# A change to a kernel

A Trainium2 kernel in raw Bass. Each change is traced through the code before it is run; then its result is given, and at the end why.

## The inputs

From the reference program:

~~~python
D_MODEL = 1024
BATCH = 1
SEQ = 512
DEPTH = 1
DEC_BATCH = 8
DEC_SEQ = 1
PAST_LEN = 4096
PAGE_SIZE = 128
D_CONV = D_MODEL
CONV_K = 31
GLA_HEADS = 4
GLA_DK = D_MODEL // 2
GLA_DV = D_MODEL
GLA_HK = GLA_DK // GLA_HEADS
GLA_HV = GLA_DV // GLA_HEADS
GLA_RANK = 16
GLA_TAU = 16.0
GLA_CHUNK = 64
D_FF = ((8 * D_MODEL // 3 + 255) // 256) * 256
N_ADA = 9
EPS = 1e-6
IN_SPLITS = (D_CONV, D_CONV, GLA_DK, GLA_DK, GLA_DV, GLA_DV, GLA_RANK, D_MODEL, D_MODEL)
N_IN = sum(IN_SPLITS)
kernel_name = 'hybrid_conformer_gla_decoder_step'
_drawn_inputs = setup_inputs
def setup_inputs(seed: int = 0) -> dict:
    key = jax.random.key(seed)
    ks = jax.random.split(key, 40)
    def nrm(k, shape, scale):
        return jax.random.normal(k, shape, dtype=jnp.float32) * scale
    def gain(k, shape):
        return 1.0 + nrm(k, shape, 0.02)
    L = DEPTH
    return {
        'x_prompt': nrm(ks[0], (BATCH, SEQ, D_MODEL), 1.0),
        'x_sample': nrm(ks[1], (DEC_BATCH, DEC_SEQ, D_MODEL), 1.0),
        'c_prompt': nrm(ks[2], (BATCH, D_MODEL), 1.0),
        'c_sample': nrm(ks[3], (DEC_BATCH, D_MODEL), 1.0),
        'state_conv': nrm(ks[4], (L, DEC_BATCH, CONV_K - 1, D_CONV), 0.5),
        'state_gla': nrm(ks[5], (L, DEC_BATCH, GLA_HEADS, GLA_HK, GLA_HV), 0.5),
        'w_ada': nrm(ks[6], (L, D_MODEL, N_ADA * D_MODEL), 0.5 * D_MODEL ** -0.5),
        'b_ada': nrm(ks[7], (L, N_ADA * D_MODEL), 0.01),
        'norm_ffn1': gain(ks[8], (L, D_MODEL)),
        'ffn1_gate': nrm(ks[9], (L, D_MODEL, D_FF), D_MODEL ** -0.5),
        'ffn1_up': nrm(ks[10], (L, D_MODEL, D_FF), D_MODEL ** -0.5),
        'ffn1_down': nrm(ks[11], (L, D_FF, D_MODEL), D_FF ** -0.5),
        'norm_mix': gain(ks[12], (L, D_MODEL)),
        'w_in': nrm(ks[13], (L, D_MODEL, N_IN), D_MODEL ** -0.5),
        'conv_w': nrm(ks[14], (L, CONV_K, D_CONV), CONV_K ** -0.5),
        'conv_b': nrm(ks[15], (L, D_CONV), 0.02),
        'conv_ln_g': gain(ks[16], (L, D_CONV)),
        'conv_ln_b': nrm(ks[17], (L, D_CONV), 0.02),
        'w_conv_out': nrm(ks[18], (L, D_CONV, D_MODEL), D_CONV ** -0.5),
        'w_alpha': nrm(ks[19], (L, GLA_RANK, GLA_DK), GLA_RANK ** -0.5),
        'b_alpha': nrm(ks[20], (L, GLA_DK), 0.1),
        'gla_norm': gain(ks[21], (L, GLA_DV)),
        'w_gla_out': nrm(ks[22], (L, GLA_DV, D_MODEL), GLA_DV ** -0.5),
        'w_out': nrm(ks[23], (L, D_MODEL, D_MODEL), D_MODEL ** -0.5),
        'norm_ffn2': gain(ks[24], (L, D_MODEL)),
        'ffn2_gate': nrm(ks[25], (L, D_MODEL, D_FF), D_MODEL ** -0.5),
        'ffn2_up': nrm(ks[26], (L, D_MODEL, D_FF), D_MODEL ** -0.5),
        'ffn2_down': nrm(ks[27], (L, D_FF, D_MODEL), D_FF ** -0.5),
        'norm_final': gain(ks[28], (D_MODEL,)),
        'w_ada_final': nrm(ks[29], (D_MODEL, 2 * D_MODEL), 0.5 * D_MODEL ** -0.5),
        'b_ada_final': nrm(ks[30], (2 * D_MODEL,), 0.01),
    }
def setup_inputs(seed=0):
    import zlib
    import numpy as np
    out = dict(_drawn_inputs(seed))
    spreads = {}
    factors = {'norm_ffn1': 8.0,
     'conv_b': 8.0,
     'conv_ln_g': 64.0,
     'conv_ln_b': 64.0,
     'gla_norm': 64.0,
     'norm_ffn2': 22.698,
     'norm_final': 7.582,
     'b_ada_final': 4.214}
    for name, (base, spread) in spreads.items():
        noise = np.random.default_rng([zlib.crc32(name.encode()), seed]).standard_normal(out[name].shape)
        drawn = base * np.exp(spread * noise) if base else spread * noise
        out[name] = __import__('jax').numpy.asarray(drawn.astype(out[name].dtype))
    for name, factor in factors.items():
        out[name] = (out[name] * factor).astype(out[name].dtype)
    return out
~~~

## The kernel

This version passes the check below. Parts that the changes do not touch are left out, as marked.

~~~python
from contextlib import ExitStack
import numpy as np
import concourse.bass as bass
from concourse import mybir
F32 = mybir.dt.float32
F32R = mybir.dt.float32r
BF16 = mybir.dt.bfloat16
U16 = mybir.dt.uint16
ALU = mybir.AluOpType
ACT = mybir.ActivationFunctionType
AX_X = mybir.AxisListType.X
P = 128
D = 1024
KT = D // P
NP = 512
NS = 8
N = NP + NS
HALF = N // 2
FF = 2816
TAPS = 31
HEADS = 4
DK = 128
DV = 256
RANK = 16
CH = 128
NC = NP // CH
LEVELS = [64, 32, 16, 8, 4, 2, 1]
EPS = 1e-6
# ... lines 29 to 32 left out
VECS = ["norm_ffn1", "norm_mix", "norm_ffn2", "norm_final", "conv_b", "conv_ln_g", "conv_ln_b",
        "gla_norm", "b_alpha"]
VROW = {name: 8 * j for j, name in enumerate(VECS)}
NVEC = 8 * 8 + 4
# ... lines 37 to 39 left out
LN_EXP, SILU, SIGMOID, EXP_TANH = "natural_log_exp_and_others", "silu_and_others", "sigmoid_and_others", "exp_and_others"
CONSTS = 32
CONSTS_START = 3
CONSTS_SMALL = 9
NADA = 88
CG = 32
(SH1, SC1, GT1, SH2, SC2, GT2, SH3, SC3, GT3, SHF, SCF) = range(11)
class Lin:
    def __init__(self, base, per=0, i=None):
        self.base, self.per, self.i = base, per, i
    def __add__(self, k):
        return Lin(self.base + k, self.per, self.i)
    def half(self):
        return Lin(self.base // 2, self.per // 2, self.i)
    def value(self, mul=1, add=0):
        v = self.base * mul + add
        return v if self.i is None else self.i * (self.per * mul) + v
class Chain:
    def __init__(self, eng, sem):
        self.eng, self.sem, self.n = eng, sem, Lin(0)
# ... lines 60 to 68 left out
    def wait(self, back=0):
        self.eng.wait_ge(self.sem, self.n.value(add=-back))
    def link(self, ins):
        self.mark(ins)
        self.wait()
# ... lines 74 to 78 left out
ADA0 = 8
# ... lines 80 to 92 left out
def decoder_step(nc, a, o):
    at, UNITS = plan()
    A = {k: v for k, v in a.items()}
    with ExitStack() as ctx:
        def sb(name, shape, dt=F32):
            return ctx.enter_context(nc.sbuf_tensor(name, shape, dt))
# ... lines 99 to 106 left out
        def sem(name):
            return ctx.enter_context(nc.semaphore(name))
# ... lines 109 to 114 left out
        BF = 2 * KT * N
# ... lines 116 to 127 left out
        work = sb("work", [P, BF])
# ... lines 129 to 143 left out
        xtok, convs, vtok, ytok, o_lo = overlay(
            ("xtok", [P, 4, D], F32), ("convs", [P, 2 * D + KT * NS * TAPS], F32),
            ("vtok", [P, NC, D], F32), ("ytok", [P, 4, D], F32), ("o_lo", [P, KT, N], F32R))
        rows, o_hi, u = overlay(("rows", [P, 2 * D + 4 * P], F32), ("o_hi", [P, KT, N], F32R),
                                ("u", [P, KT, UP], F32))
        raw_a, d = overlay(("raw_a", [P, 2, KT, 256], F32), ("d", [P, KT, N], F32))
        lb = sb("lb", [P, HEADS, N])
        rows_a = lb[:, 0:2, 0:256]
        sg = sb("sg", [P, 4, N])
        mod = sb("mod", [P, NADA, 10])
        vt = sb("vt", [P, NVEC + NADA])
        cw = sb("cw", [P, TAPS * KT])
        masks = sb("masks", [P, len(LEVELS) + 1, P], BF16)
        ident = sb("ident", [P, P])
        ones = sb("ones", [P, P])
        sel = sb("sel", [P, 10])
        eps = sb("eps", [P, 1])
        c_f = sb("c_f", [P, KT, CG])
# ... lines 162 to 167 stand in the diff
        x_rows_d = nc.dram_tensor("x_rows_d", [NS, 4 * N], F32, kind="Internal").ap()
        ysrow = d[0:NS, 0:2, :].rearrange("p a n -> p (a n)")[:, 0:D]
        crow = rows[0:9, 0:D]
        xsrow = rows[0:NS, D:2 * D]
# ... lines 172 to 177 stand in the diff
            slot = m.base % 2
            loads = (m + (-ADA0 - slot)).half() + (ADA0 + 5) // 6 + 1
            return raw_a[:, slot], s_araw[slot], loads.value(16)
        def first_slot(i):
            slot = i % 6
            return raw_a[:, slot] if slot < 2 else raw_w[:, slot - 2], s_araw[slot], 16 * (i // 6 + 1)
        pu = [ctx.enter_context(nc.psum_tensor(f"pu{p}", [P, 2, 512], F32)) for p in range(2)]
        pg = ctx.enter_context(nc.psum_tensor("pg", [P, 4, 512], F32))
        gates_d = nc.dram_tensor("gates_d", [3, KT, P, N], F32, kind="Internal").ap()
        def sems(**names):
            return {k: sem(v) for k, v in names.items()}
        s_raw = [sem("raw0_loaded"), sem("raw1_loaded")]
        s_free = sem("raw_slabs_found_free")
# ... lines 191 to 197 stand in the diff
        s_ad = sem("ada_rows_in_psum")
        s_ar, s_at, s_mod = sem("ada_rows_ready"), sem("ada_rows_transposed"), sem("modulation_ready")
        s_sq, s_sqf, s_ss = sem("square_ready"), sem("square_added"), sem("sums_in_psum")
        s_root, s_rstd, s_xn = sem("root_ready"), sem("rstd_ready"), sem("x_times_rstd")
# ... lines 202 to 234 left out
        def flat(v):
            return v.rearrange("p o n -> p (o n)")
# ... lines 237 to 241 left out
        def _(sp):
            def cols(w, c, k=KT, r0=0):
                v = w[r0:r0 + k * P, :].rearrange("(k p) n -> p k n", p=P)
                return v[:, :, bass.ds(c if isinstance(c, int) else sp.snap(c), 256)]
            def load(n, slot, src, k=KT):
                if n.i is not None or n.base >= 4:
# ... lines 248 to 253 stand in the diff
                load(n, 0, cols(w, c, k, r0), k)
                w2, c2 = c2 if c2 is not None else (w, c + 256)
                load(n + 2, 1, cols(w2, c2, k, r0), k)
            def ffn(which):
                wg, wu, wd = (A[f"ffn{which}_{w}"][0] for w in ("gate", "up", "down"))
                for g in range(3):
                    r0 = sum(GROUPS[:g]) * P
                    n0 = at[f"up{which}_{g}"]
                    for i, k in bodies(sp, GROUPS[g] // 2, n0 == 0):
                        c = r0 if i is None else i * 256 + (r0 + 256 * k)
                        pair(Lin(n0 + 4 * k, 4, i), wg, c, (wu, c))
                    with sp.Fori(0, 2) as i:
                        pair(Lin(at[f"down{which}_{g}"], 4, i), wd, i * 512, k=GROUPS[g], r0=r0)
            sp.dma_start(xsrow, A["x_sample"].rearrange("b t d -> (b t) d")).then_inc(s_ld["xs"], 16)
            for name in VECS:
                v = A[name] if name == "norm_final" else A[name][0]
                r = v.shape[0] // P
                sp.dma_start(vrow[VROW[name]:VROW[name] + r, :], v.rearrange("(r n) -> r n", n=P)
# ... lines 272 to 281 stand in the diff
            pair(Lin(at["alr"]), w_in, W_IN["a"], (w_in, W_IN["a"]))
            for name, w, c in (("qk", w_in, W_IN["q"]), ("v", w_in, W_IN["v"])):
                with sp.Fori(0, 2) as i:
                    pair(Lin(at[name], 4, i), w, i * 512 + c)
            with sp.Fori(0, 2) as i:
                for j, g in enumerate(("r", "gc", "gg")):
                    pair(Lin(at["gates"] + 4 * j, 12, i), w_in, i * 512 + W_IN[g])
            for name, w in (("yconv", "w_conv_out"), ("ygla", "w_gla_out"), ("out", "w_out")):
                with sp.Fori(0, 2) as i:
# ... lines 291 to 293 left out
            for a, b in ((0, 4), (4, 6), (6, 8)):
                sp.wait_ge(s_ye, b)
                sp.dma_start(yp[:, :, a * P:b * P], ytok[:, :, a * P:b * P]).then_inc(s_fin, 16)
            sp.wait_ge(s_yse, 1)
            sp.dma_start(o["y_sample"].rearrange("b t d -> (b t) d"), ysrow).then_inc(s_fin, 16)
            sp.wait_ge(s_fin, 64)
        @block.gpsimd
        def _(pool):
# ... lines 302 to 311 left out
                pool.dma_start(dst, v[:, :, FIRST[i] * 256:FIRST[i] * 256 + 256]).then_inc(s_loaded, 16)
            nc.gpsimd.memset(ident[:], 0.0).then_inc(s_const, 1)
            nc.gpsimd.memset(ones[:], 1.0).then_inc(s_const, 1)
# ... lines 315 to 320 stand in the diff
                pool.wait_ge(s_const, CONSTS_START + 1 + j)
                nc.gpsimd.affine_select(out=sel[:], in_=sel[:], compare_op=ALU.not_equal, fill=1.0,
                                        base=-CG * j, pattern=[[-1, 10]], channel_multiplier=1).then_inc(s_const, 1)
            nc.gpsimd.memset(eps[:], EPS).then_inc(s_const, 1)
            for i in range(1, 8):
                first_load(i)
            nc.gpsimd.memset(masks[:], 0.0).then_inc(s_const, 1)
            n = CONSTS_SMALL + 1
            pool.wait_ge(s_const, n)
            for l, h in enumerate(LEVELS):
                v = masks[:, l, :].rearrange("p (b e t) -> p b e t", e=2, t=h)
                nc.gpsimd.memset(v[:, :, 1, :], 1.0).then_inc(s_const, 1)
                n += 1
                for base, step in ((0, 1), (h - 1, -1)):
                    pool.wait_ge(s_const, n)
                    nc.gpsimd.affine_select(out=v, in_=v, compare_op=ALU.is_ge, fill=0.0, base=base,
                                            pattern=[[-step * 2 * h, P // (2 * h)], [0, 2], [0, h]],
                                            channel_multiplier=step).then_inc(s_const, 1)
                    n += 1
            nc.gpsimd.affine_select(out=masks[:, 7, :], in_=masks[:, 7, :], compare_op=ALU.not_equal,
                                    fill=1.0, base=0, pattern=[[-1, P]], channel_multiplier=1
                                    ).then_inc(s_const, 1)
            assert n + 1 == CONSTS
            with pool.Fori(0, (36 - ADA0) // 2) as i:
                for j in range(2):
                    ada_load(Lin(ADA0 + j, 2, i), w_ada, i * 512 + 256 * (ADA0 + j))
            with pool.Fori(0, 4) as i:
                for j in range(2):
# ... lines 349 to 355 stand in the diff
                pool.dma_start(convs[0:120, g * D:(g + 1) * D], rows_st[g]).then_inc(s_ld["st"], 16)
            st_in = A["state_gla"][0].rearrange("b h k v -> h k b v")
            st_out = o["gla_s"][0].rearrange("b h k v -> h k b v")
            pool.wait_ge(s_done, at["conv"])
            pool.dma_start(walpha, A["w_alpha"][0]).then_inc(s_ld["wa"], 16)
# ... lines 361 to 364 left out
            pool.dma_start(o["conv_p"][0, 0], flat(sg[:])[0:TAPS - 1, 0:D]).then_inc(s_cst, 16)
# ... lines 366 to 390 left out
        def _(pe):
            mm = nc.tensor.matmul
# ... lines 393 to 424 left out
            def ada(m):
                slot = m.base % 2
                src, s_loaded, v = ada_slot(m)
                pe.wait_ge(s_ar, m.value(add=-1))
                pe.wait_ge(s_loaded, v)
                ada_rows_of(src, slot).then_inc(s_ad, 1)
# ... lines 431 to 436 left out
            def ada_transpose(m):
                slot = m.base % 2
                if m.i is not None or m.base >= 2:
                    pe.wait_ge(s_mod, m.value(add=-1))
                pe.wait_ge(s_ar, m.value(1, 1))
                for e in range(2):
                    last = mm(pg[:, slot, 10 * e:10 * e + 10], rows_a[:, slot, e * P:(e + 1) * P], sel[:],
                              start=True, stop=True)
                last.then_inc(s_at, 1)
            def sums(src, ps=pg, start=True, stop=True):
                for e in range(2):
                    last = mm(ps[:, e, 0:HALF], ones[:], src[:, e * HALF:(e + 1) * HALF],
# ... lines 449 to 457 stand in the diff
                    pe.wait_ge(s_ar, i - 1)
                src, s_loaded, v = first_slot(i)
                pe.wait_ge(s_te, 1)
                pe.wait_ge(s_loaded, v)
                ada_rows_of(src, i % 2).then_inc(s_ad, 1)
            def first_transpose(i):
                slot = i % 2
                pe.wait_ge(s_ar, i + 1)
                if i >= 2:
                    pe.wait_ge(s_mod, i - 1)
                for e in range(2):
                    last = mm(pg[:, slot, 10 * e:10 * e + 10], rows_a[:, slot, e * P:(e + 1) * P], sel[:],
                              start=True, stop=True)
                last.then_inc(s_at, 1)
            pe.wait_ge(s_const, CONSTS_START)
            pe.wait_ge(s_ld["c"], 32)
# ... lines 474 to 524 stand in the diff
                    for i, k in bodies(pe, GROUPS[g] // 2, g == 0):
                        if g == 0 and i is None:
                            unit_pair(Lin(n0), h_hi, h_lo, s_h, (which - 1) * 3 * KT, rest if which == 1 else None)
                        for c in range(4):
                            if g or i is not None or c >= 2:
# ... lines 530 to 538 left out
            pe.wait_ge(s_mod, ADA_SLABS - 2)
# ... lines 540 to 542 left out
            def state_transposes(t0):
                pe.wait_ge(s_ld["st"], 32)
                pe.wait_ge(s_rstd, 2)
# ... lines 546 to 554 left out
            for i, k in bodies(pe, 4, 1):
                if i is None:
                    unit_pair(Lin(at["conv"]), h_hi, h_lo, s_h, KT)
                    pe.wait_ge(s_rstd, 2)
                    ada_transpose(Lin(ADA_SLABS - 2))
                    ada_transpose(Lin(ADA_SLABS - 1))
                    pe.wait_ge(s_mod, ADA_SLABS)
# ... lines 562 to 576 left out
            def logits(h):
                b = 2 * (h % 2)
                if h == 0:
                    pe.wait_ge(s_evac[0], at["alr"] // 2 + 2)
                    pe.wait_ge(s_ld["wa"], 16)
# ... lines 582 to 623 left out
            def k_transposes(h):
# ... lines 625 to 627 left out
                nc.tensor.transpose(pg[0:NS, 3, 0:DK], M_[:, 0, NP:N], ident[:]).then_inc(s_kt, 1)
# ... lines 629 to 692 left out
            sums(sg[:, 2, :]).then_inc(s_ss, 1)
            norm_sums(2)
            def o_sums(h):
                pe.wait_ge(s_osq, h + 1)
                pe.wait_ge(s_rstd, 3)
# ... lines 698 to 731 left out
        def _(act):
            af = nc.scalar.activation
            chain = Chain(act, s_ac)
# ... lines 735 to 742 left out
            def first_rows(i):
                slot = i % 2
                if i >= 2:
                    act.wait_ge(s_at, i - 1)
                act.wait_ge(s_ad, i + 1)
                nc.scalar.copy(rows_a[:, slot], pg[:, 2 + slot, 0:256]).then_inc(s_ar, 1)
            def ada_rows(m):
                slot = m.base % 2
                if m.i is not None or m.base >= 2:
                    act.wait_ge(s_at, m.value(add=-1))
                act.wait_ge(s_ad, m.value(1, 1))
                nc.scalar.copy(rows_a[:, slot], pg[:, 2 + slot, 0:256]).then_inc(s_ar, 1)
            def psum(p):
# ... lines 756 to 762 stand in the diff
            def rstd(ss, then, ps=pg):
                act.wait_ge(s_ss, ss)
                chain.link(af(halves(sg[:, 3, :]), ps[:, 0:2, 0:HALF], ACT.Ln, scale=1 / D, bias=eps[:]))
                af(sg[:, 3, :], sg[:, 3, :], ACT.Exp, scale=-0.5).then_inc(s_root, 1)
                if then is not None:
                    act.preload_act_table_set(then)
            def modulate(j, sc, sh, tiles=range(KT)):
                for t in tiles:
                    act.wait_ge(s_xn, KT * j + t + 1)
                    full = sg[:, t % 2, 0:NP]
                    af(full, full, ACT.Identity, bias=mod[:, 8 * sh + t, 0:1], scale=mod[:, 8 * sc + t, 0:1]
                       ).then_inc(s_hf, 1)
                    act.wait_ge(s_hf, KT * j + t + 1)
                    nc.scalar.copy(h_hi[:, t, 0:NP], full).then_inc(s_hh, 1)
            act.dma_start(crow[0:1, :], A["c_prompt"]).then_inc(s_ld["c"], 16)
# ... lines 778 to 813 stand in the diff
                        ada_rows(Lin(m + c // 2, 2, i))
                for g in range(3):
                    n0 = at[f"up{which}_{g}"]
                    a0 = (which - 1) * (FF // P) + sum(GROUPS[:g])
                    for i, k0 in bodies(act, GROUPS[g] // 2, n0 == 0):
                        for c in range(4):
# ... lines 820 to 822 left out
                            if c < 2:
                                act.wait_ge(s_a, hidden(HIDDEN0))
                                af(halves(sg[:, c, :]), psum(c), ACT.Silu).then_inc(s_evac[c], 1)
# ... lines 826 to 831 left out
                    if g == 2:
                        act.preload_act_table_set(LN_EXP)
                        for c in range(8):
                            step(Lin(n0 + c), n0 + c + 2 < UNITS)
                            ada_part(c, ADA_DOWN[g], None)
                            square((1, 4)[which - 1], Lin(c), x, s_x, (2, 6)[which - 1] * KT)
                    else:
                        with act.Fori(0, 2) as i:
                            for c in range(4):
# ... lines 841 to 847 stand in the diff
            def conv_units(i, n0, per):
                for c in range(4):
                    n = Lin(n0 + c, per, i)
                    step(n)
                    if c < 2:
                        if i is not None:
                            act.wait_ge(s_evac[c], n.half().value())
                        af(halves(sg[:, c, :]), psum(c), ACT.Sigmoid).then_inc(s_evac[c], 1)
                    elif i is None:
# ... lines 857 to 866 left out
            for e in (1, 0):
                nc.scalar.copy(alr[:, e * HALF:(e + 1) * HALF], pu[0][0:RANK, e, 0:HALF]).then_inc(s_evac[e], 2)
# ... lines 869 to 874 left out
            def z_out(h):
                act.wait_ge(s_lg, h + 1)
                b = 2 * (h % 2)
                af(halves(lb[:, h, :]), pg[:, b:b + 2, 0:HALF], ACT.Identity,
                   bias=vt[:, VROW["b_alpha"] + h:VROW["b_alpha"] + h + 1]).then_inc(s_z, 1)
            def log1p(heads):
# ... lines 881 to 884 left out
                chain.wait()
                for h in heads:
                    w = sg[:, 2 + h % 2, :]
                    af(w, w, ACT.Ln, bias=ones[:, 0:1]).then_inc(s_l, 1)
            for i, k in bodies(act, 2, 1):
                for c in range(4):
                    step(Lin(at["qk"] + 4 * k + c, 4, i))
                    af(halves(tile(qk, Lin(2 * c + k, 1, i).value())), psum(c % 2), ACT.Copy,
                       scale=DK ** -0.5 if i is None else 1.0).then_inc(s_evac[c % 2], 1)
# ... lines 894 to 907 left out
            with act.Fori(0, 2) as i:
                for c in range(4):
                    step(Lin(at["v"] + c, 4, i))
                    nc.scalar.copy(halves(sg[:, c, :]), psum(c % 2)).then_inc(s_evac[c % 2], 1)
                    if c >= 2:
# ... lines 913 to 917 left out
                        nc.scalar.copy(vs[:, bass.ds(f, DV)], pg[0:NS, 2, 0:DV]).then_inc(s_v, 1)
# ... lines 919 to 929 left out
            def exp(h, l):
                act.wait_ge(s_gd, h.value(8, l + 2))
                af(E_[:, l % 2, :], E_[:, l % 2, :], ACT.Exp, scale=1 / 16).then_inc(s_ge, 1)
            act.preload_act_table_set(EXP_TANH)
            with act.Fori(0, 2) as i:
                for hh in range(2):
                    h = Lin(hh, 2, i)
                    for s in range(6):
                        gate(i, 6 * hh + s)
                        if s == 0:
                            af(EB, tile(lb, h.value()), ACT.Exp, scale=1 / 16).then_inc(s_ge, 1)
                            act.wait_ge(s_gd, h.value(8, 1))
                            af(E_[:, 0, :], E_[:, 0, :], ACT.Exp, scale=1 / 16).then_inc(s_ge, 1)
# ... lines 943 to 945 left out
                        if s == 1:
                            act.wait_ge(s_kt, h.value(1, 1))
                            nc.scalar.copy(KTK, pg[:, 2, :].rearrange("p (c n) -> p c n", c=NC)).then_inc(s_kr, 1)
                            nc.scalar.copy(ks8[:], pg[0:NS, 3, 0:DK]).then_inc(s_kr, 1)
# ... lines 950 to 956 left out
                        if s == 5:
                            dst = qk[:, bass.ds(h.value(2), 2), :]
                            act.wait_ge(s_o, h.value(2, 1))
                            nc.scalar.copy(dst[:, :, NP:N], pg[:, 2, 0:2 * NS].rearrange("p (t b) -> p t b", t=2)
# ... lines 961 to 965 left out
            act.wait_ge(s_oe, 2 * HEADS)
            act.preload_act_table_set(LN_EXP)
            for h in range(HEADS):
# ... lines 969 to 975 stand in the diff
                   bias=vt[:, VROW["conv_ln_b"] + t:VROW["conv_ln_b"] + t + 1]).then_inc(s_hf, 1)
                act.wait_ge(s_hf, 2 * KT + t + 1)
                nc.scalar.copy(h_hi[:, t, :], d[:, t, :]).then_inc(s_hh, 1)
            act.preload_act_table_set(LN_EXP)
            def o_roots(h):
                for j in (h, h + 1):
                    b = 2 * (j % 2)
                    act.wait_ge(s_os, j + 1)
                    af(halves(lb[:, j, :]), pg[:, b:b + 2, 0:HALF], ACT.Ln, scale=1 / DV, bias=eps[:]).then_inc(s_ol, 1)
                act.wait_ge(s_ol, h + 2)
                af(lb[:, h:h + 2, :], lb[:, h:h + 2, :], ACT.Exp, scale=-0.5).then_inc(s_om, 1)
# ... lines 987 to 1003 left out
                    act.wait_ge(s_mf, i * 4 + (c + 1))
                    nc.scalar.copy(tile(h_hi, i * 4 + c), sg[:, c % 2, :]).then_inc(s_mh, 1)
            for i, k in bodies(act, 2, 1):
# ... lines 1007 to 1016 stand in the diff
                   scale=mod[:, 8 * SCF + t, 0:1]).then_inc(s_yn, 1)
            act.wait_ge(s_yt, 1)
            nc.scalar.copy(ysrow.rearrange("p (e n) -> p e n", e=2), pu[0][0:NS, :, :]).then_inc(s_yse, 1)
        @block.vector
        def _(dve):
            V = nc.vector
            chain = Chain(dve, s_dv)
# ... lines 1024 to 1038 left out
            def vec(r):
                return vt[:, r:r + KT].unsqueeze(2).to_broadcast([P, KT, 10])
            def first_out(i):
                m = FIRST[i]
                dve.wait_ge(s_at, i + 1)
                bias = vt[:, NVEC + 2 * m:NVEC + 2 * m + 2].unsqueeze(2).to_broadcast([P, 2, 10])
                V.tensor_tensor(mod[:, 2 * m:2 * m + 2, :], pg[:, i % 2, 0:20].rearrange("p (t c) -> p t c", t=2),
                                bias, ALU.add).then_inc(s_mod, 1)
                if i % 2:
                    dve.wait_ge(s_mod, i + 1)
                    sc = mod[:, 8 * SC1 + i - 1:8 * SC1 + i + 1, :]
                    gain = vt[:, VROW["norm_ffn1"] + i - 1:VROW["norm_ffn1"] + i + 1].unsqueeze(2).to_broadcast([P, 2, 10])
                    chain.link(V.scalar_tensor_tensor(sc, sc, 1.0, gain, ALU.add, ALU.mult))
            def ada_out(m):
                dve.wait_ge(s_at, m.value(1, 1))
                bias = vt[:, bass.ds(m.value(2, NVEC), 2)].unsqueeze(2).to_broadcast([P, 2, 10])
                V.tensor_tensor(mod[:, bass.ds(m.value(2), 2), :],
                                pg[:, m.base % 2, 0:20].rearrange("p (t c) -> p t c", t=2), bias, ALU.add
                                ).then_inc(s_mod, 1)
            def scale_of(j, gain):
                dve.wait_ge(s_mod, 4 * j + 4)
                chain.link(V.scalar_tensor_tensor(part(j), part(j), 1.0, vec(VROW[gain]), ALU.add, ALU.mult))
            def gate_of(j):
# ... lines 1062 to 1075 stand in the diff
                chain.link(V.scalar_tensor_tensor(halves(w), ps, D * EPS, halves(r), ALU.add, ALU.mult))
                chain.link(V.tensor_tensor(w, w, r, ALU.mult))
                return V.scalar_tensor_tensor(r, w, -3.0 * D, r, ALU.add, ALU.mult)
            def refine(r, ps, n):
                w = sg[:, 2, :]
                chain.link(V.tensor_tensor(w, r, r, ALU.mult))
                chain.link(V.scalar_tensor_tensor(halves(w), ps, n * EPS, halves(w), ALU.add, ALU.mult))
                chain.link(V.tensor_scalar(w, w, -0.5 / n, 1.5, ALU.mult, ALU.add))
                return V.tensor_tensor(r, r, w, ALU.mult)
            def rstd(j, ps=pg):
                dve.wait_ge(s_root, j)
                refine_d(sg[:, 3, :], ps[:, 0:2, 0:HALF]).then_inc(s_rstd, 1)
            def first_tiles(t):
                for k in (t, t + 1):
                    if k >= 2:
                        dve.wait_ge(s_h, k - 1)
                    V.tensor_tensor(sg[:, k % 2, 0:NP], x[:, k, 0:NP], sg[:, 3, 0:NP], ALU.mult).then_inc(s_xn, 1)
                two = slice(t, t + 2)
                rs = sg[:, 3, NP:N].unsqueeze(1).to_broadcast([P, 2, NS])
                chain.link(V.tensor_tensor(hs[:, two, :], x[:, two, NP:N], rs, ALU.mult))
                chain.link(V.tensor_tensor(hs[:, two, :], hs[:, two, :], part(SC1)[:, two, 1:9], ALU.mult))
                chain.link(V.tensor_tensor(hs[:, two, :], hs[:, two, :], part(SH1)[:, two, 1:9], ALU.add))
                chain.link(V.tensor_copy(h_hi[:, two, NP:N], hs[:, two, :]))
                V.tensor_tensor(h_lo[:, two, NP:N], hs[:, two, :], h_hi[:, two, NP:N].bitcast(F32), ALU.subtract)
                for k in (t, t + 1):
                    dve.wait_ge(s_hh, k + 1)
                    V.tensor_tensor(h_lo[:, k, 0:NP], sg[:, k % 2, 0:NP], h_hi[:, k, 0:NP].bitcast(F32),
                                    ALU.subtract).then_inc(s_h, 1)
            def modulate(j, sc, sh, final=False):
                rstd(j + 1)
                dve.wait_ge(s_rstd, j + 1)
                def samples():
                    rs = sg[:, 3, NP:N].unsqueeze(1).to_broadcast([P, KT, NS])
                    chain.link(V.tensor_tensor(hs[:], x[:, :, NP:N], rs, ALU.mult))
                    chain.link(V.tensor_tensor(hs[:], hs[:], part(sc)[:, :, 1:9], ALU.mult))
                    if final:
                        V.tensor_tensor(x[:, :, NP:N], hs[:], part(sh)[:, :, 1:9], ALU.add).then_inc(s_ys, 1)
                    else:
                        chain.link(V.tensor_tensor(hs[:], hs[:], part(sh)[:, :, 1:9], ALU.add))
                        chain.link(V.tensor_copy(h_hi[:, :, NP:N], hs[:]))
                        V.tensor_tensor(h_lo[:, :, NP:N], hs[:], h_hi[:, :, NP:N].bitcast(F32), ALU.subtract)
                def normed(t):
                    if final and t >= 2:
                        dve.wait_ge(s_yn, t - 1)
                    if not final and t >= 2:
                        dve.wait_ge(s_h, KT * j + t - 1)
                    V.tensor_tensor(sg[:, t % 2, 0:NP], x[:, t, 0:NP], sg[:, 3, 0:NP], ALU.mult).then_inc(s_xn, 1)
                def staged(t):
                    dve.wait_ge(s_yt, t + 2)
                    V.tensor_copy(ytok[:, :, t * P:(t + 1) * P], pg[:, t % 4, :].rearrange("p (c n) -> p c n", c=4)
                                  ).then_inc(s_ye, 1)
                normed(0)
                for t in range(KT):
                    if t + 1 < KT:
                        normed(t + 1)
                    if t == 0:
                        samples()
                    if final:
                        staged(t)
                    if not final:
                        dve.wait_ge(s_hh, KT * j + t + 1)
                        V.tensor_tensor(h_lo[:, t, 0:NP], sg[:, t % 2, 0:NP], h_hi[:, t, 0:NP].bitcast(F32),
                                        ALU.subtract).then_inc(s_h, 1)
            def residual(n, m, gt):
# ... lines 1140 to 1148 left out
                V.tensor_tensor(tile(x, m, NP, N), tile(x, m, NP, N), t8[:, p, :], ALU.add).then_inc(s_x, 1)
            def last_residual(n, m, gt, more=True):
                dve.wait_ge(s_done, n.value(1, 1))
                residual(n, m, gt)
                if more:
# ... lines 1154 to 1192 stand in the diff
                        ada_out(Lin(m + c // 2, 2, i))
                a0 = (which - 1) * (FF // P)
                for g in range(3):
# ... lines 1196 to 1278 left out
            def sample_conv():
# ... lines 1280 to 1287 left out
                chain.wait()
                for t in range(KT):
                    chain.mark(V.tensor_reduce(d[:, t, NP:N], sT[:, t], AX_X, ALU.add))
                chain.wait()
# ... lines 1292 to 1353 left out
            def merge(h, l):
# ... lines 1355 to 1357 left out
                V.copy_predicated(SC.rearrange("p (c t) -> p c t", c=NC),
                                  masks[:, l:l + 1, :].bitcast(U16).to_broadcast([P, NC, CH]),
                                  pg[:, l % 2, :].rearrange("p (c t) -> p c t", c=NC)).then_inc(s_gp, 1)
# ... lines 1361 to 1367 left out
            with dve.Fori(0, 2) as i:
                conv.loop(i, 46)
                chain.loop(i, 5)
                for hh in range(2):
                    h = Lin(hh, 2, i)
                    for s in range(6):
# ... lines 1374 to 1440 left out
                        if c == 11:
                            for t in range(5):
                                chain.link(V.tensor_tensor(lb[:, 0, :], (d if t == 0 else lb)[:, 0, :],
                                                           d[:, t + 1, :], ALU.add))
            conv.end(2)
            chain.end(2)
            conv.wait()
            dve.wait_ge(s_gsp[2], 6 * 16)
            dve.wait_ge(s_gsp[3], 6 * 16)
# ... lines 1450 to 1456 stand in the diff
            def scaled(t):
                V.tensor_tensor(d[:, t, :], d[:, t, :], sg[:, 3, :], ALU.mult).then_inc(s_xn, 1)
            centered(0)
# ... lines 1460 to 1467 left out
            dve.wait_ge(s_rstd, 3)
# ... lines 1469 to 1475 left out
            def o_rstd(h):
# ... lines 1477 to 1479 left out
                refine(lb[:, h, :], pg[:, 2 * (h % 2):2 * (h % 2) + 2, 0:HALF], DV).then_inc(s_or, 1)
# ... lines 1481 to 1489 left out
            for i, k in bodies(dve, 2, 1):
# ... lines 1491 to 1497 left out
                for c in range(4):
# ... lines 1499 to 1504 left out
                    V.tensor_tensor(ot, ot, tile(lb, Lin(2 * k + c // 2, 2, i).value()), ALU.mult).then_inc(s_ox, 1)
# ... lines 1506 to 1558 left out
~~~

## The check

Each version is built for the chip and then run in the instruction-level simulator with its race detector on. The run must end, and the outputs must be finite and agree with the reference within bounds. A version can fail by a data race, a semaphore race, a deadlock, NaN or inf, wrong values, a read of memory that it has not written, or a refusal by the build. The simulator fills memory that was never written with NaN and refuses most reads of bytes that still belong to an earlier tile.

## Change 1, to the kernel above

~~~diff
--- before.py
+++ after.py
@@ -162,6 +162,7 @@
         t8 = sb("t8", [P, 2, NS])
         hs = sb("hs", [P, KT, NS])
         ks8 = sb("ks8", [NS, DK])
+        tsum, troot, tw = (sb(f"token_{n}", [P, 5]) for n in ("sums", "root", "work"))
         walpha, alr = work[0:RANK, 0:HEADS * DK], work[0:RANK, HEADS * DK:HEADS * DK + N]
         x_rows = x[0:NS, 0:4, :].rearrange("p a n -> p (a n)")
         vs, km = x_rows[:, 0:D], x_rows[:, D:2 * D].rearrange("p (b n) -> p b n", b=NS)
@@ -172,6 +173,8 @@
         vrow = rows[0:NVEC, 2 * D:2 * D + P]
         brow = rows[0:NADA, 2 * D + P:2 * D + 2 * P]
         cwrow = rows[0:TAPS * 4, 2 * D + 2 * P:2 * D + 4 * P].rearrange("p (g n) -> p g n", g=2)
+        diag = sg[:, 2, 0:NP].rearrange("p (c n) -> p c n", c=NC)
+        diag_s = sg[0:NS, 2, NP:N]
         srow = convs[0:120, 0:2 * D].rearrange("p (g n) -> p g n", g=2)
         sT = convs[:, 2 * D:].rearrange("p (t b j) -> p t b j", t=KT, b=NS)
         def ada_slot(m):
@@ -191,7 +194,9 @@
         s_hi, s_lo, s_done = sem("w_hi_ready"), sem("w_lo_ready"), sem("unit_done")
         s_evac = [sem("even_unit_out_of_psum"), sem("odd_unit_out_of_psum")]
         s_const = sem("consts_ready")
-        s_ld = {k: sem("loaded_" + k) for k in ("x", "c", "xs", "vec", "b", "cw", "st", "wa")}
+        s_ld = {k: sem("loaded_" + k) for k in ("c", "xs", "vec", "b", "cw", "st", "wa")}
+        s_x0 = [sem(f"x_chunk{c}_loaded") for c in range(4)]
+        s_ts, s_tsd, s_dg, s_rb = sem("token_sums_by_act"), sem("token_sums_by_dve"), sem("rstd_diagonals_ready"), sem("rstd_spread")
         s_tp, s_te, s_td = sem("start_transposed"), sem("start_read_by_act"), sem("start_read_by_dve")
         s_cf = sem("c_cleared")
         s_araw = [sem(f"ada_raw{j}_loaded") for j in range(6)]
@@ -248,6 +253,9 @@
                     sp.wait_ge(s_lo, n.value(add=-2))
                     sp.sem_inc(s_free, 1)
                 elif n.base == 2:
+                    cwr = A["conv_w"][0].rearrange("j (t n) -> (j t) n", n=P)
+                    for g in range(2):
+                        sp.dma_start(cwrow[:, g, :], cwr[g * 124:(g + 1) * 124, :]).then_inc(s_ld["cw"], 16)
                     sp.wait_ge(s_araw[0], 32)
                 sp.dma_start(raw[:, slot, 0:k, :], src).then_inc(s_raw[slot], 16)
             def pair(n, w, c, c2=None, k=KT, r0=0):
@@ -272,10 +280,6 @@
                              ).then_inc(s_ld["vec"], 16)
             sp.dma_start(brow[0:72, :], A["b_ada"][0].rearrange("(r n) -> r n", n=P)).then_inc(s_ld["b"], 16)
             sp.dma_start(brow[72:88, :], A["b_ada_final"].rearrange("(r n) -> r n", n=P)).then_inc(s_ld["b"], 16)
-            cwr = A["conv_w"][0].rearrange("j (t n) -> (j t) n", n=P)
-            for g in range(2):
-                sp.dma_start(cwrow[:, g, :], cwr[g * 124:(g + 1) * 124, :]).then_inc(s_ld["cw"], 16)
-            sp.wait_ge(s_araw[1], 16)
             ffn(1)
             with sp.Fori(0, 4) as i:
                 pair(Lin(at["conv"], 4, i), w_in, i * 256 + W_IN["cb"], (w_in, i * 256 + W_IN["ca"]))
@@ -315,6 +319,7 @@
             pool.wait_ge(s_const, 1)
             nc.gpsimd.affine_select(out=ident[:], in_=ident[:], compare_op=ALU.not_equal, fill=1.0,
                                     base=0, pattern=[[-1, P]], channel_multiplier=1).then_inc(s_const, 1)
+            pool.wait_ge(s_ld["c"], 32)
             first_load(0)
             nc.gpsimd.memset(sel[:], 0.0).then_inc(s_const, 1)
             for j in range(4):
@@ -349,7 +354,8 @@
                     ada_load(Lin(36 + j, 2, i), A["w_ada_final"], i * 512 + 256 * j)
             pool.dma_start(o["conv_s"][0, :, 0:TAPS - 2, :], A["state_conv"][0, :, 1:TAPS - 1, :]
                            ).then_inc(s_cpy, 16)
-            pool.wait_ge(s_te, 5)
+            pool.wait_ge(s_ts, 3)
+            pool.wait_ge(s_tsd, 2)
             pool.wait_ge(s_tp, 3 + KT)
             rows_st = A["state_conv"][0].rearrange("(g b) j f -> g (b j) f", g=2)
             for g in range(2):
@@ -449,9 +455,9 @@
                               start=start, stop=stop)
                 return last
             def norm_sums(q, ps=pg):
-                pe.wait_ge(s_sqf, KT * (q + 1) - 1)
+                pe.wait_ge(s_sqf, KT * q - 1)
                 sums(sg[:, 2, :], ps, stop=False)
-                pe.wait_ge(s_sq, KT * (q + 1))
+                pe.wait_ge(s_sq, KT * q)
                 sums(sg[:, 1, :], ps, start=False).then_inc(s_ss, 1)
             def first_ada(i):
                 if i >= 2:
@@ -474,51 +480,54 @@
             for t in range(KT):
                 last = nc.tensor.transpose(pg[:, 0, 10 * t:10 * t + 9], crow[:, t * P:(t + 1) * P], ident[0:9, 0:9])
             last.then_inc(s_tp, 1)
-            pe.wait_ge(s_ld["x"], 64)
+            pe.wait_ge(s_ld["vec"], 16 * len(VECS))
+            pe.wait_ge(s_ld["b"], 32)
+            nc.tensor.transpose(pg[:, 1, 0:NVEC], vrow, ident[0:NVEC, 0:NVEC])
+            nc.tensor.transpose(pg[:, 1, NVEC:NVEC + NADA], brow, ident[0:NADA, 0:NADA]).then_inc(s_tp, 1)
+            pe.wait_ge(s_ld["xs"], 16)
+            pe.wait_ge(s_te, 1)
+            for t in range(KT):
+                last = nc.tensor.transpose(pg[:, 0, NS * t:NS * t + NS], xsrow[:, t * P:(t + 1) * P], ident[0:NS, 0:NS])
+            last.then_inc(s_tp, 1)
+            for c in range(4):
+                pe.wait_ge(s_x0[c], 16)
             for t in range(KT):
                 if t >= 4:
-                    pe.wait_ge(s_td if t % 2 else s_te, (2 + t // 2 - 2) if t % 2 == 0 else t // 2 - 1)
+                    pe.wait_ge(s_td if t % 2 else s_te, 3 + (t - 5) // 2 if t % 2 else 2 + (t - 4) // 2)
                 for c in range(4):
                     last = nc.tensor.transpose(pu[t % 4 // 2][:, t % 2, c * P:(c + 1) * P],
                                                xtok[:, c, t * P:(t + 1) * P], ident[:])
                 last.then_inc(s_tp, 1)
-            pe.wait_ge(s_ld["xs"], 16)
-            for t in range(KT):
-                last = nc.tensor.transpose(pg[:, 0, NS * t:NS * t + NS], xsrow[:, t * P:(t + 1) * P], ident[0:NS, 0:NS])
-            last.then_inc(s_tp, 1)
-            pe.wait_ge(s_ld["vec"], 16 * len(VECS))
-            pe.wait_ge(s_ld["b"], 32)
-            pe.wait_ge(s_ld["cw"], 32)
-            nc.tensor.transpose(pg[:, 1, 0:NVEC], vrow, ident[0:NVEC, 0:NVEC])
-            nc.tensor.transpose(pg[:, 1, NVEC:NVEC + NADA], brow, ident[0:NADA, 0:NADA])
-            for g in range(2):
-                last = nc.tensor.transpose(pg[:, 1, 160 + g * 124:160 + g * 124 + 124], cwrow[:, g, :],
-                                           ident[0:124, 0:124])
-            last.then_inc(s_tp, 1)
+            pe.wait_ge(s_dg, 1)
+            pe.wait_ge(s_td, 6)
+            for c in range(NC):
+                mm(pu[1][:, 1, c * CH:(c + 1) * CH], ones[:], diag[:, c, :], start=True, stop=True)
+            pe.wait_ge(s_te, 5)
+            mm(pu[1][:, 0, 0:NS], ones[0:NS, :], diag_s, start=True, stop=True).then_inc(s_rb, 1)
+            pe.wait_ge(s_const, CONSTS_SMALL)
             first_ada(0)
             first_ada(1)
-            pe.wait_ge(s_const, CONSTS_SMALL)
-            pe.wait_ge(s_td, 6)
             first_transpose(0)
-            first_ada(2)
             first_transpose(1)
-            pe.wait_ge(s_te, 5)
-            norm_sums(0, pu[1])
-            for i in range(3, ADA0 - 2):
-                first_ada(i)
-                first_transpose(i - 1)
-            first_transpose(ADA0 - 3)
             def rest(k):
-                if k == 4:
-                    first_ada(ADA0 - 2)
-                    first_ada(ADA0 - 1)
-                elif k == 6:
-                    first_transpose(ADA0 - 2)
-                    first_transpose(ADA0 - 1)
+                if k in (2, 4, 6):
+                    first_ada(k)
+                    first_ada(k + 1)
+                    first_transpose(k)
+                    first_transpose(k + 1)
+                if k == 6:
                     pe.wait_ge(s_const, CONSTS)
+                    pe.wait_ge(s_ld["cw"], 32)
+                    pe.wait_ge(s_mod, ADA0)
+                    for g in range(2):
+                        last = nc.tensor.transpose(pg[:, 1, 160 + g * 124:160 + g * 124 + 124], cwrow[:, g, :],
+                                                   ident[0:124, 0:124])
+                    last.then_inc(s_tp, 1)
             def ffn(which):
                 def ada_part(c, m, i):
                     if which == 1:
+                        if m == ADA0 and i is None and c == 1:
+                            pe.wait_ge(s_td, 7)
                         (ada_transpose if c % 2 else ada)(Lin(m + c // 2, 2, i))
                 for g in range(3):
                     n0 = at[f"up{which}_{g}"]
@@ -756,7 +765,7 @@
                 return pu[p][:, :, 0:HALF]
             def square(q, t, src, s=None, v=0):
                 if t.i is not None or t.base >= 2:
-                    act.wait_ge(s_sqf, t.value(add=KT * q - 1))
+                    act.wait_ge(s_sqf, t.value(add=KT * (q - 1) - 1))
                 if s is not None:
                     act.wait_ge(s, t.value(add=v + 1))
                 af(sg[:, t.base % 2, :], tile(src, t.value()), ACT.Square).then_inc(s_sq, 1)
@@ -778,36 +787,42 @@
             act.dma_start(crow[1:9, :], A["c_sample"]).then_inc(s_ld["c"], 16)
             xp = A["x_prompt"][0].rearrange("(c p) d -> c p d", p=P)
             for c in range(4):
-                act.dma_start(xtok[:, c, :], xp[c]).then_inc(s_ld["x"], 16)
-            act.wait_ge(s_cf, 1)
+                act.dma_start(xtok[:, c, :], xp[c]).then_inc(s_x0[c], 16)
+            act.wait_ge(s_cf, 2)
             act.wait_ge(s_tp, 1)
             af(c_f[:, :, 0:9], pg[:, 0, 0:80].rearrange("p (t n) -> p t n", n=10)[:, :, 0:9], ACT.Silu
                ).then_inc(s_te, 1)
             act.preload_act_table_set(LN_EXP)
-            for t in range(0, KT, 2):
-                act.wait_ge(s_tp, 2 + t)
+            def token_sums(rows, src, col):
+                af(flat(sg[0:rows, 0:2, :])[:, 0:D], src, ACT.Square, accum_out=tsum[0:rows, col:col + 1]).then_inc(s_ts, 1)
+            def first_copy(t):
+                act.wait_ge(s_tp, 4 + t)
                 nc.scalar.copy(x[:, t, 0:NP], pu[t % 4 // 2][:, 0, :]).then_inc(s_te, 1)
-            act.wait_ge(s_te, 5)
-            act.wait_ge(s_td, 5)
-            for t in range(0, 4):
-                square(0, Lin(t), x)
+            act.wait_ge(s_ld["xs"], 16)
+            token_sums(NS, xsrow, 4)
+            for c in (0, 2):
+                act.wait_ge(s_x0[c], 16)
+                act.wait_ge(s_ts, 1 + c // 2)
+                token_sums(P, xtok[:, c, :], c)
+            first_copy(0)
+            first_copy(2)
+            act.wait_ge(s_ts, 3)
+            act.wait_ge(s_tsd, 2)
+            act.wait_ge(s_const, CONSTS_SMALL)
+            chain.link(af(troot[:], tsum[:], ACT.Ln, scale=1 / D, bias=eps[:]))
+            af(troot[:], troot[:], ACT.Exp, scale=-0.5).then_inc(s_root, 1)
+            act.preload_act_table_set(SILU)
+            first_copy(4)
+            first_copy(6)
             first_rows(0)
-            for t in range(4, KT):
-                square(0, Lin(t), x)
             first_rows(1)
-            first_rows(2)
-            rstd(1, SILU, pu[1])
             modulate(0, SC1, SH1, range(0, 2))
-            first_rows(3)
-            first_rows(4)
-            modulate(0, SC1, SH1, range(2, 4))
-            first_rows(5)
             split_hi(Lin(0), 0, 0)
             split_hi(Lin(1), 1, 0)
-            modulate(0, SC1, SH1, range(4, 6))
-            first_rows(6)
-            first_rows(7)
-            modulate(0, SC1, SH1, range(6, KT))
+            for t in range(2, KT, 2):
+                first_rows(t)
+                first_rows(t + 1)
+                modulate(0, SC1, SH1, range(t, t + 2))
             def ffn(which):
                 def ada_part(c, m, i):
                     if which == 1 and c % 2 == 0:
@@ -841,7 +856,7 @@
                                 step(Lin(n0 + c, 4, i))
                                 ada_part(c, ADA_DOWN[g], i)
             ffn(1)
-            rstd(2, SIGMOID)
+            rstd(1, SIGMOID)
             ada_rows(Lin(ADA_SLABS - 2))
             ada_rows(Lin(ADA_SLABS - 1))
             modulate(1, SC2, SH2)
@@ -969,7 +984,7 @@
                 af(work_t[:, 2 * h:2 * h + 2, :], qk[:, 2 * h:2 * h + 2, :], ACT.Square).then_inc(s_osq, 1)
             for t in range(KT):
                 square(2, Lin(t), d, s_cen)
-            rstd(4, SILU)
+            rstd(3, SILU)
             for t in range(KT):
                 act.wait_ge(s_xn, 2 * KT + t + 1)
                 af(d[:, t, :], d[:, t, :], ACT.Silu, scale=vt[:, VROW["conv_ln_g"] + t:VROW["conv_ln_g"] + t + 1],
@@ -1007,10 +1022,10 @@
                 for c in range(4):
                     step(Lin(at["out"] + 4 * k + c, 4, i))
                     square(3, Lin(4 * k + c, 4, i), x, s_x, 3 * KT)
-            rstd(5, SILU)
+            rstd(4, SILU)
             modulate(3, SC3, SH3)
             ffn(2)
-            rstd(6, None)
+            rstd(5, None)
             for t in range(KT):
                 act.wait_ge(s_xn, 4 * KT + t + 1)
                 af(x[:, t, 0:NP], sg[:, t % 2, 0:NP], ACT.Identity, bias=mod[:, 8 * SHF + t, 0:1],
@@ -1062,14 +1077,14 @@
                 dve.wait_ge(s_mod, 4 * j + 4)
                 chain.link(V.tensor_scalar(part(j), part(j), 0.5, None, ALU.mult))
             def add_square(q, t):
-                dve.wait_ge(s_sq, t.value(add=KT * q + 1))
+                dve.wait_ge(s_sq, t.value(add=KT * (q - 1) + 1))
                 if t.i is None and t.base == 0:
                     V.tensor_copy(sg[:, 2, :], sg[:, 0, :]).then_inc(s_sqf, 1)
                 else:
-                    dve.wait_ge(s_sqf, t.value(add=KT * q))
+                    dve.wait_ge(s_sqf, t.value(add=KT * (q - 1)))
                     V.tensor_tensor(sg[:, 2, :], sg[:, 2, :], sg[:, t.base % 2, :], ALU.add).then_inc(s_sqf, 1)
             def last_square(q):
-                dve.wait_ge(s_sqf, KT * (q + 1) - 1)
+                dve.wait_ge(s_sqf, KT * q - 1)
                 dve.sem_inc(s_sqf, 1)
             def refine_d(r, ps):
                 w = sg[:, 2, :]
@@ -1154,39 +1169,54 @@
                     step(n)
             V.memset(c_f[:], 0.0).then_inc(s_cf, 1)
             V.memset(t8[:], 0.0).then_inc(s_a, HIDDEN0)
-            for t in range(1, KT, 2):
-                dve.wait_ge(s_tp, 2 + t)
+            V.memset(tsum[:], 1.0).then_inc(s_cf, 1)
+            def first_copy(t):
+                dve.wait_ge(s_tp, 4 + t)
                 V.tensor_copy(x[:, t, 0:NP], pu[t % 4 // 2][:, 1, :]).then_inc(s_td, 1)
-            dve.wait_ge(s_tp, 2 + KT)
-            V.tensor_copy(x[:, :, NP:N], pg[:, 0, 0:KT * NS].rearrange("p (t n) -> p t n", n=NS)).then_inc(s_td, 1)
-            dve.wait_ge(s_tp, 3 + KT)
-            chain.link(V.tensor_copy(vt[:], pg[:, 1, 0:NVEC + NADA]))
-            V.tensor_copy(cw[:], pg[:, 1, 160:160 + TAPS * KT]).then_inc(s_td, 1)
+            def token_sums(c):
+                dve.wait_ge(s_x0[c], 16)
+                V.scalar_tensor_tensor(flat(lb[:, 2:4, :])[:, 0:D], xtok[:, c, :], 1.0, xtok[:, c, :],
+                                       ALU.mult, ALU.mult, accum_out=tsum[:, c:c + 1]).then_inc(s_tsd, 1)
+            dve.wait_ge(s_tp, 2)
+            V.tensor_copy(vt[:], pg[:, 1, 0:NVEC + NADA]).then_inc(s_td, 1)
+            dve.wait_ge(s_td, 1)
             gains = vt[:, 0:VROW["norm_final"] + KT]
             chain.link(V.tensor_scalar(gains, gains, -0.5 / D, None, ALU.mult))
             gains = vt[:, VROW["conv_ln_g"]:VROW["conv_ln_g"] + KT]
             chain.link(V.tensor_scalar(gains, gains, -0.5 / D, None, ALU.mult))
-            for t in range(4):
-                add_square(0, Lin(t))
+            dve.wait_ge(s_tp, 3)
+            V.tensor_copy(x[:, :, NP:N], pg[:, 0, 0:KT * NS].rearrange("p (t n) -> p t n", n=NS)).then_inc(s_td, 1)
+            dve.wait_ge(s_cf, 2)
+            token_sums(1)
+            dve.wait_ge(s_tsd, 1)
+            token_sums(3)
+            first_copy(1)
+            first_copy(3)
+            dve.wait_ge(s_root, 1)
+            chain.link(V.scalar_tensor_tensor(tw[:], tsum[:], D * EPS, troot[:], ALU.add, ALU.mult))
+            chain.link(V.tensor_tensor(tw[:], tw[:], troot[:], ALU.mult))
+            chain.link(V.scalar_tensor_tensor(troot[:], tw[:], -3.0 * D, troot[:], ALU.add, ALU.mult))
+            V.tensor_scalar(diag_s, ident[0:NS, 0:NS], troot[0:NS, 4:5], None, ALU.mult)
+            for c in range(NC):
+                last = V.tensor_scalar(diag[:, c, :], ident[:], troot[:, c:c + 1], None, ALU.mult)
+            last.then_inc(s_dg, 1)
+            first_copy(5)
+            first_copy(7)
+            dve.wait_ge(s_rb, 1)
+            V.tensor_copy(sg[:, 3, 0:NP], pu[1][:, 1, :])
+            V.tensor_copy(sg[:, 3, NP:N], pu[1][:, 0, 0:NS]).then_inc(s_rstd, 1)
+            dve.wait_ge(s_rstd, 1)
             first_out(0)
-            for t in range(4, KT - 1):
-                add_square(0, Lin(t))
-            last_square(0)
             first_out(1)
-            rstd(1, pu[1])
-            dve.wait_ge(s_rstd, 1)
             first_tiles(0)
-            first_out(2)
-            first_out(3)
-            first_tiles(2)
-            first_out(4)
-            first_out(5)
             split_lo(Lin(0), 0, 0)
             split_lo(Lin(1), 1, 0)
-            first_tiles(4)
-            first_out(6)
-            first_out(7)
-            first_tiles(6)
+            for t in range(2, KT, 2):
+                first_out(t)
+                first_out(t + 1)
+                first_tiles(t)
+            dve.wait_ge(s_tp, 4 + KT)
+            V.tensor_copy(cw[:], pg[:, 1, 160:160 + TAPS * KT]).then_inc(s_td, 1)
             def ffn(which, gt):
                 def ada_part(c, m, i):
                     if which == 1 and c % 2:
@@ -1450,7 +1480,7 @@
             V.tensor_tensor(sg[:, 2, :], lb[:, 0, :], d[:, 6, :], ALU.add).then_inc(s_ln, 1)
             dve.wait_ge(s_ln, 1)
             V.tensor_tensor(sg[:, 2, :], sg[:, 2, :], d[:, 7, :], ALU.add).then_inc(s_ln, 1)
-            dve.wait_ge(s_ss, 3)
+            dve.wait_ge(s_ss, 2)
             chain.link(V.tensor_scalar(halves(sg[:, 3, :]), pg[:, 0:2, 0:HALF], 1 / D, None, ALU.mult))
             def centered(t):
                 V.tensor_tensor(d[:, t, :], d[:, t, :], sg[:, 3, :], ALU.subtract).then_inc(s_cen, 1)
~~~

### Trace

1. Hunks in diff order.
- New tiles `tsum`, `troot`, `tw`, `[P, 5]` F32: 60 bytes per partition.
- Views `diag` = `sg[:, 2, 0:512]` and `diag_s` = `sg[0:8, 2, 512:520]`.
- `s_ld["x"]` becomes `s_x0[0..3]`; `s_ts, s_tsd, s_dg, s_rb` are new.
- SP: `cwrow` loads move into `load` at `n.base == 2`; `sp.wait_ge(s_araw[1], 16)` goes.
- Pool: wait on `s_ld["c"]` before `first_load(0)`; the state load waits on `s_ts`, `s_tsd`.
- `norm_sums`, `square`, `add_square`, `last_square`: base lowered by KT. `rstd` arguments and one `s_ss` wait lowered by 1.
- PE: start transposes reordered, spreading matmuls into `pu[1]`, `rest(2/4/6)`, `cwrow` transposes late, wait `s_td` 7.
- ACT and DVE: per-token sums, root on `[P, 5]`, new order of copies, slabs and splits.

2. `s_tp`: c gives 1, vectors 2, samples 3, x tile t gives 4+t (last 11), cw 12. Waits: ACT 1 and `4 + t`; DVE 2, 3, `4 + t`, then `4 + KT` = 12; Pool `3 + KT` = 11, the last x transpose. All agree.

3. `s_te`: c_f 1, tiles 0, 2, 4, 6 give 2..5. `s_td`: vt 1, samples 2, tiles 1, 3, 5, 7 give 3..6, cw 7. PE for t=4 waits te 2 (tile 0, `pu[0]` bank 0), t=5 td 3 (tile 1), t=6 te 3 (tile 2), t=7 td 4 (tile 3). Each frees exactly its own bank.

4. PSUM at the start. Sample transposes into `pg` bank 0 wait `s_te` 1, after ACT's read. Vectors go to bank 1. Spreading matmuls write `pu[1]` bank 1 after td 6 (tile 7 copied) and bank 0 after te 5 (tile 6 copied). DVE reads both after `s_rb` 1. Four `start=True` matmuls share a bank; that clears bits, not data, and none accumulates. `first_transpose(0)` and `(1)` reuse `pg` banks 0 and 1 after td 6, hence after both DVE reads.

5. Token sums. ACT writes scratch `sg[:, 0:2]` flat 0:1024 of 1040 three times: samples, c=0 after `s_ts` 1, c=2 after `s_ts` 2. DVE writes `lb[:, 2:4]` twice with `s_tsd` 1 between; `rows_a` is `lb[:, 0:2]`, disjoint. Is column 4 of `tsum` unwritten on partitions 8..127? `V.memset(tsum[:], 1.0)` fills it, and ACT waits `s_cf` 2 before accumulating, as does DVE. Columns 0, 2, 4 by ACT, 1, 3 by DVE. Does the accumulator output replace that 1.0 or add to it? The Trainium skill (ScalarE activation tables) says the results are summed in the engine's accumulator, an output separate from the destination; a summation over the earlier contents is not indicated, though the DVE form's reduction rests on its builder.

6. Root. ACT waits `s_ts` 3, `s_tsd` 2, `s_const` 9. Pool counts: ident 1, ones 2, select 3, sel 4, four selects 8, eps 9; `eps` is written. Ln is linked before Exp. DVE computes w=(S+D·EPS)·r·r, then (w−3D)·r = −2D·rstd; the gains carry −0.5/D from the `vt` scaling after `s_td` 1. Signs cancel as with `refine_d`.

7. Spread. `ones.T @ diag` gives out[m, n] = rstd of token c·128+n, and `xtok[:, c, :]` has that token on partition n. `diag_s` is 8x8 with `ones[0:NS, :]`, both from partition 0. All operands are F32 in SBUF, output F32 in PSUM: legal. Does PE read a diagonal that is incomplete? `s_dg` rides on the last of five DVE instructions; the skill's PSUM page calls VectorE's queue strict FIFO, and its VectorE page has each unheld-by-sequencer op follow the previous pipe's flush, so the last completion covers the others. Likewise the first `sg[:, 3]` copy before `s_rstd` 1. The explicit wait on `s_rstd` supplies the read-after-write fence.

8. Reuse of `sg`. `first_tiles` writes `sg[:, 0:2]`, the ACT scratch; `s_root` 1 follows `s_ts` 3, so it is ordered. `x` tiles from ACT reach DVE through te 5, PE, `s_rb`. `diag` is next overwritten by DVE after `s_rb`.

9. `xtok` reuse by `convs`: readers are PE (`s_tp` 11), ACT (`s_ts` 3), DVE (`s_tsd` 2); Pool waits for all three. `xsrow` in `rows` is read by ACT before `s_root`, and DVE is past it before later users.

10. Start deadlock? Pool waits for c, issued by ACT unconditionally. ACT's root needs `s_tsd` 2, and DVE reaches those sums after `s_tp` 3, which needs te 1 only. DVE then needs tiles 1 and 3 (tp 5, 7), unblocked. DVE waits `s_root`; ACT gets there after tiles 0 and 2. PE tiles 4..7 need te 2, td 3, te 3, td 4, all before the root. No cycle. SP issues cw before waiting for `s_araw[0]` 32, which needs only the reuse of slab 0.

11. Slabs. i=0, 1 precede the unit pair. DVE at t=2 needs `first_out(2)`, `(3)` before `first_tiles(2)`, so PE must call `rest(2)` before waiting for h tile 2. The call site is left out, but the previous `rest(6)` made transposes 6 and 7, on which h tile 6 depended in the same way; the call must precede that wait. Middle trip k=4: `first_ada(5)` waits `s_ar` 4, `first_transpose(4)` waits `s_ar` 5 and `s_mod` 3; ACT `first_rows(4)` waits `s_at` 3, `s_ad` 5. Last, k=6: `s_ar` up to 8, then `s_mod` 8. All reached.

12. The splits now run after slab 1 rather than slab 5. Could they overwrite `raw_w`, where slabs 2..5 lie? The definition of `raw_w` is left out. Four slots of KT·256 floats are 8192, which fits `work` (8320), while the two-unit cadence of `s_lo` suggests split buffers of 2·1024 each. If `raw_w` lay under the split buffers it would race; the printed lines do not show that.

13. cw. `rest(6)` waits `s_ld["cw"]` 32 and `s_mod` 8, so DVE has read slab 7 from `pg` bank 1 before columns 160..407 are written. DVE copies after tp 12, td 7. PE waits td 7 at c=1 before `ada_transpose(8)` in bank 0, hence before `ada_transpose(9)` in bank 1. The `m` passed at the first body is left out; ADA0 is the next slab after the first eight.

14. Renumbering. q=1: squares need `s_sqf` t−1, `add_square` waits `s_sq` t+1, `norm_sums(1)` waits 7 then 8, `last_square(1)` 7. Sums: norm 1 →1, conv mean →2 (DVE waits 2), norm 2 →3, then 4, 5, matching `rstd(1), rstd(3), rstd(4), rstd(5)`. `s_root` and `s_rstd` keep their first increment from the token path, so `rstd(j + 1)` waits still match.

15. Seven more semaphores and 60 bytes are small. No printed line yields a fault. Riskiest is the write of `pg` bank 1 by the late cw transposes, closed by `pe.wait_ge(s_mod, ADA0)` before and `pe.wait_ge(s_td, 7)` after. The remaining risk is the hidden placement of `raw_w`. The forecast is a pass.

Verdict before the run: it passes the check (chance of passing: 77 in 100).

### Result

The version passed the check. It also gave the right result on a Trainium2 chip.

## Why change 1 passed

A near version failed with a data race:

~~~text
RaceCondition: Single-core race (core 0)
READ(eps) without proper synchronization with prior op WRITE(eps) which is Pool instruction #15, but this READ is only synchronized with Pool instructions through #8.
Prior Instruction I-660 :  PL Memset out=[dt.float32@eps_set:[[1, 128], [1, 1]]] mode=Const constant=897988541  update:S[consts_ready]++1
Current Instruction I-7831 : ACT Activation wait:S[token_sums_by_dve]>=2 out=[dt.float32@token_root_set:[[5, 128], [1, 5]]] in=[dt.float32@token_sums_set:[[5, 128], [1, 5]], dt.float32@eps_set:[[1, 128], [1, 1]], 0.0009765625, 0] func=ActivationFunctionType.Ln  update:S[act_step]++1
~~~

From that version to this one:

~~~diff
--- before.py
+++ after.py
@@ -809,4 +809,5 @@
             act.wait_ge(s_ts, 3)
             act.wait_ge(s_tsd, 2)
+            act.wait_ge(s_const, CONSTS_SMALL)
             chain.link(af(troot[:], tsum[:], ACT.Ln, scale=1 / D, bias=eps[:]))
             af(troot[:], troot[:], ACT.Exp, scale=-0.5).then_inc(s_root, 1)
~~~

The place that could most easily break is the early read of `eps`. In the kernel before the change, ACT first used it in `rstd(1, SILU, pu[1])`. That waited on `s_ss`, and PE had passed `pe.wait_ge(s_const, CONSTS_SMALL)` before `norm_sums(0, pu[1])`, so the Pool write was covered at second hand.

The change computes the root from `tsum` instead. PE's `CONSTS_SMALL` wait now comes after the `s_rb` matmuls, which themselves depend on ACT's root. ACT's other waits, `s_ts` 3 and `s_tsd` 2, concern sums and loads, not `eps`.

Pool raises `s_const` to 3 with `ident` and `ones`, 4 with the `sel` memset, 8 with its four selects, and 9 with `eps`. `act.wait_ge(s_const, CONSTS_SMALL)` waits for 9.

The near version lacks exactly that line. Its message names ACT's Ln reading `eps`, ordered only through Pool instruction #8, while the memset is #15. The deciding rule comes from the code and the message: a cross-engine read needs a wait chain that reaches the write. Whether the near version would read a stale `eps` on a chip is not run. The passing version also gave the right result on the chip.

The trace in hindsight. The forecast was right. Step 6 decided it: ACT "waits `s_ts` 3, `s_tsd` 2, `s_const` 9", with `eps` counted as 9. Recounting agrees.

Step 7 is false where the VectorE page is said to have "each unheld-by-sequencer op follow the previous pipe's flush": that page says a next op that is not held starts earlier. The strict FIFO queue and the tested result remain.

Steps 12 and 13 rested on left-out lines, the definition of `raw_w` and the first `m` of `ada_part`; step 11 left out the `rest` call site. Step 5 left the DVE `accum_out` form to its builder. The result shows that none of these failed. Step 15 named the cw transposes as riskiest, although the near version's race was on `eps`.

To carry over. When a computation moves ahead of a matmul whose wait used to cover a constant, recheck each constant it reads, such as the bias tile, and count the semaphore up to the increment of the instruction that writes it.
